# A change to a kernel

A Trainium2 kernel in raw Bass. Each change is traced through the code before it is run; then its result is given, and at the end why.

## The inputs

From the reference program:

~~~python
D_MODEL = 2048
BATCH = 1
SEQ = 256
DEPTH = 2
CHUNK = 64
N_META = 16
Q_BLOCK = 128
N_MIXERS = 4
NORM_EPS = 1e-6
LN_EPS = 1e-5
SWA_HEADS = 32
SWA_KV_HEADS = 8
SWA_GROUP = SWA_HEADS // SWA_KV_HEADS
SWA_HEAD_DIM = D_MODEL // SWA_HEADS
SWA_WINDOW = 128
SWA_WINDOW_CHUNKS = SWA_WINDOW // CHUNK
DIFF_HEAD_DIM = 128
DIFF_HEADS = D_MODEL // (2 * DIFF_HEAD_DIM)
CONV_WIDTH = 31
MLA_HEADS = 16
MLA_Q_RANK = 512
MLA_KV_RANK = 512
MLA_NOPE_DIM = 128
MLA_ROPE_DIM = 64
MLA_V_DIM = 128
ROPE_THETA = 10000.0
D_FF = 4 * D_MODEL
N_SWA_LAYERS = (DEPTH + N_MIXERS - 1) // N_MIXERS
N_DIFF_LAYERS = (DEPTH + N_MIXERS - 2) // N_MIXERS
N_CONV_LAYERS = (DEPTH + N_MIXERS - 3) // N_MIXERS
N_MLA_LAYERS = (DEPTH + N_MIXERS - 4) // N_MIXERS
kernel_name = "hybrid_chunk_causal_interleaved_trunk"
~~~

The reference program's inputs, by name, type and shape:

~~~text
x: float32 [1, 256, 2048]
meta_tokens: float32 [16, 2048]
mix_pre_g: float32 [2, 2048]
mix_post_g: float32 [2, 2048]
ffn_pre_g: float32 [2, 2048]
ffn_post_g: float32 [2, 2048]
swa_w_in: float32 [1, 2048, 3072]
swa_sinks: float32 [1, 32]
swa_w_out: float32 [1, 2048, 2048]
diff_w_in: float32 [1, 2048, 6144]
diff_lam_q1: float32 [1, 128]
diff_lam_k1: float32 [1, 128]
diff_lam_q2: float32 [1, 128]
diff_lam_k2: float32 [1, 128]
diff_subln_g: float32 [1, 256]
diff_w_out: float32 [1, 2048, 2048]
conv_w_pw1: float32 [0, 2048, 4096]
conv_b_pw1: float32 [0, 4096]
conv_w_dw: float32 [0, 31, 2048]
conv_b_dw: float32 [0, 2048]
conv_ln_g: float32 [0, 2048]
conv_ln_b: float32 [0, 2048]
conv_w_pw2: float32 [0, 2048, 2048]
conv_b_pw2: float32 [0, 2048]
mla_w_in: float32 [0, 2048, 1088]
mla_q_norm_g: float32 [0, 512]
mla_kv_norm_g: float32 [0, 512]
mla_w_uq: float32 [0, 512, 3072]
mla_w_ukv: float32 [0, 512, 4096]
mla_w_out: float32 [0, 2048, 2048]
ffn_w1: float32 [2, 2048, 8192]
ffn_w2: float32 [2, 8192, 2048]
~~~

## The kernel

This version passes the check below. Parts that the changes do not touch are left out, as marked.

~~~python
from contextlib import ExitStack, contextmanager
import math
import numpy as np
import concourse.bass as bass
from concourse import mybir
from concourse.alu_op_type import AluOpType as ALU
F32 = mybir.dt.float32
F32R = mybir.dt.float32r
ACT = mybir.ActivationFunctionType
AX = mybir.AxisListType
P = 128
D = 2048
SEQ = 256
META = 16
L = META + SEQ
KC = D // P
# ... lines 17 to 19 left out
CHUNK = 64
NQ = SEQ // CHUNK
# ... lines 22 to 30 left out
SWA_WIN = 2 * CHUNK
SWA_KEYS = META + SWA_WIN
DIFF_HEADS = 8
PANEL = D // GW
BLOCKS = D_FF // D
G_SWA = 0
G_SWA_Q = G_SWA + KV_GROUPS
G_WOUT0 = G_SWA_Q + PANEL
G_FFN0 = G_WOUT0 + PANEL
G_DIFF = G_FFN0 + 2 * PANEL * BLOCKS
G_WOUT1 = G_DIFF + 3 * DIFF_HEADS
G_FFN1 = G_WOUT1 + PANEL
GROUPS = G_FFN1 + 2 * PANEL * BLOCKS
LAMBDA_INIT = 0.8 - 0.6 * math.exp(-0.3)
GAIN_LOADS = 4
SMALL_LOADS = 4 + 1 + 1
MIX_PRE, MIX_POST, FFN_PRE, FFN_POST = range(4)
ATT0, ATT1, AUX, STAT = 4, 5, 6, 7
SWA_N = [META + CHUNK] + [SWA_KEYS] * 3
SWA_OFF = [0, 80, 224, 368]
DIFF_N = [META + CHUNK * (c + 1) for c in range(NQ)]
DIFF_BANK = [ATT0, ATT1, ATT1, ATT0]
DIFF_OFF = [0, 0, DIFF_N[1], DIFF_N[0]]
DIFF_PAD = [META + P, META + P, META + 2 * P, META + 2 * P]
DIFF_AT = [0, 144, 288, 560]
DIFF_P = 832
H_BLOCKS = [(0, 1), (1, 2)] + [(c, c + 2) for c in range(2, KC, 2)]
Y_STEPS = PANEL + 1
BY_CHUNK = [(g, s) for s in range(UNITS) for g in range(2)]
# ... lines 60 to 66 stand in the diff
    def __init__(self, eng, sem):
        self.eng, self.sem, self.value, self.marks = eng, sem, 0, 0
    def mark(self, instruction):
        instruction.then_inc(self.sem, 1)
        self.value = self.value + 1
        self.marks += 1
    def wait(self):
        self.eng.wait_ge(self.sem, self.value)
    @contextmanager
    def turns(self, i, count, per):
        before, marks = self.value, self.marks
        self.value = before + i * per
        yield
        assert self.marks - marks == per, (self.marks - marks, per)
        self.value, self.marks = before + count * per, marks + count * per
def trunk(nc, a, out):
    ctx = ExitStack()
    with ctx:
        def sb(name, shape, dt=F32):
            return ctx.enter_context(nc.sbuf_tensor(name, shape, dt))
        def sem(name):
            return ctx.enter_context(nc.semaphore(name))
        ps = ctx.enter_context(nc.psum_tensor("ps", [P, 8, 512], F32))
        raw = sb("raw", [P, UNITS, UK, GW])
        w_hi = sb("w_hi", [P, UNITS, UK, GW], F32R)
        w_lo = sb("w_lo", [P, UNITS, UK, GW], F32R)
        h = sb("h", [P, KC, L])
        x_hi = sb("x_hi", [P, KC, L], F32R)
        x_lo = sb("x_lo", [P, KC, L], F32R)
# ... lines 96 to 108 left out
        fold = sb("fold", [P, CHUNK])
# ... lines 110 to 114 left out
        lam_exp = sb("lam_exp", [P, 2])
        map_sign = sb("map_sign", [P, 1])
# ... lines 117 to 154 left out
        coef = sb("coef", [P, NQ, CHUNK])
# ... lines 156 to 163 left out
        def swa_o(t, e):
            return ps[0:SWA_DH, ATT0 + t, :].rearrange("p (c e r) -> p c e r", c=NQ, e=2)[:, :, e, :]
        def swa_z(z, e, tile):
            return z[CHUNK * e:CHUNK * (e + 1), tile, META:L].rearrange("p o (c r) -> p (o c) r", c=NQ)
        def meta_o(e):
            return ps[0:SWA_DH, STAT, 2 * P:3 * P].rearrange("p (g e t r) -> p g e t r", g=2, e=2, t=2)[:, :, e, :, :]
        def meta_z(z, e, tiles):
            return z[CHUNK * e:CHUNK * (e + 1), tiles, 0:META].rearrange("p (g t) r -> p g t r", g=2)
# ... lines 172 to 190 left out
        cols_done = sem("cols_done")
        sinks_ready = sem("sinks_ready")
        cols_ready = sem("cols_ready")
        lam_ready = sem("lam_ready")
# ... lines 195 to 198 left out
        h_sq_ready = sem("h_sq_ready")
# ... lines 200 to 217 left out
        v_ready = sem("v_ready")
# ... lines 219 to 263 left out
        A = slice(0, L)
        @block.sync
        def _(sp):
# ... lines 267 to 274 left out
            def load_two(G, srcs, order):
                for i, (g, s) in enumerate(order):
                    if G == G_SWA and i == UNITS:
# ... lines 278 to 292 left out
            load_two(G_SWA, [swa_cols(D), swa_cols(D + GW)], BY_CHUNK)
            load(G_SWA + 2, swa_cols(D + 2 * GW))
            load(G_SWA + 3, swa_cols(D + 3 * GW))
# ... lines 296 to 330 left out
        def _(pool):
# ... lines 332 to 338 left out
            pool.affine_select(out=fold[:, :], in_=fold[:, :], compare_op=ALU.not_equal, fill=1.0,
                               base=0, pattern=[[-1, CHUNK]], channel_multiplier=1).then_inc(consts, 1)
            pool.wait_ge(consts, 5)
            pool.affine_select(out=fold[:, :], in_=fold[:, :], compare_op=ALU.not_equal, fill=1.0,
                               base=-CHUNK, pattern=[[-1, CHUNK]], channel_multiplier=1).then_inc(consts, 1)
            pool.memset(q[:, :], 0.0).then_inc(zeroed, 1)
            pool.memset(q_meta[:, :], 0.0).then_inc(zeroed, 1)
            pool.memset(p_win[:, :, 0, META + CHUNK:], 0.0).then_inc(zeroed, 1)
            pool.memset(p_keys[:, :, :, :], 0.0).then_inc(zeroed, 1)
            pool.memset(pt_mq[:, :], 0.0).then_inc(zeroed, 1)
            def h_sum(B):
                pool.wait_ge(h_sq_ready, KC * B + 2)
                pool.tensor_tensor(pre_sum[:, :], y[:, 0, :], y[:, 1, :], ALU.add).then_inc(summed, 1)
                for c in range(2, KC):
                    pool.wait_ge(h_sq_ready, KC * B + c + 1)
                    pool.wait_ge(summed, (KC - 1) * B + c - 1)
                    pool.tensor_tensor(pre_sum[:, :], pre_sum[:, :], y[:, c, :], ALU.add).then_inc(summed, 1)
                pool.wait_ge(summed, (KC - 1) * (B + 1))
# ... lines 357 to 378 left out
        def _(pe):
# ... lines 380 to 407 left out
            def group(G, parity, hi, lo, tok, ready=None, at=None):
                for s in range(UNITS):
                    unit(UNITS * G + s, s, G, s, parity, hi, lo, tok, ready)
                    for work in (at or {}).get(s, ()):
                        work()
# ... lines 413 to 417 left out
            def x_chunk(B):
                return lambda c: pe.wait_ge(x_ready, KC * B + c + 1)
            def pre_stat_sum(B, n=L):
                pe.wait_ge(pre_sum_ready, B + 1)
# ... lines 422 to 430 left out
                    src = sq if ended else sq_sum
                    last = pe.matmul(ps[:, STAT, 0:n], ones[:, :], src[:, m, tok], start=(m == 0 and not ended),
                                     stop=(m == GT - 1 and ended))
                if ended:
                    last.then_inc(post_stat, 1)
            pe.wait_ge(consts, 6)
            pe.wait_ge(gains_in, 16 * GAIN_LOADS)
            pe.transpose(ps[:, 0, 0:P], gain_rows[:, :], ident[:, :]).then_inc(cols_done, 1)
            def x_turn(chunks):
                for c in chunks:
                    half, c_half = c // (KC // 2), c % (KC // 2)
                    if c_half == 0:
                        pe.wait_ge(rows_in[half], 16 * 3)
                    if c >= 4:
                        pe.wait_ge(h_ready, c - 3)
                    b = 4 + c % 4
                    pe.transpose(ps[:, b, 0:META], meta_rows[half][:, P * c_half:P * (c_half + 1)],
                                 ident[0:META, 0:META])
                    for r in range(2):
                        last = pe.transpose(ps[:, b, META + P * r:META + P * (r + 1)],
                                            rows[:, r, P * c:P * (c + 1)], ident[:, :])
                    last.then_inc(turned, 1)
            def lambda_turn():
                pe.wait_ge(small_in, 16 * SMALL_LOADS)
                pe.wait_ge(h_ready, KC)
                pe.transpose(ps[:, ATT1, 0:6], lam_rows[:, :], ident[0:6, 0:6]).then_inc(cols_done, 1)
            def lambda_sums():
# ... lines 458 to 464 stand in the diff
                for w in range(3):
                    t0 = META + CHUNK * w
                    pe.transpose(ps[:, ATT0 + j, P * w:P * (w + 1)], src[:, t0:t0 + P], ident[:, :])
                last = pe.transpose(ps[:, ATT0 + j, 3 * P:4 * P], v_first[:, P * j:P * (j + 1)], ident[:, :])
                last.then_inc(v_turned, 1)
            def swa_scores(j, g):
                pe.wait_ge(q_ready, 2 * j + g + 1)
                n = 4 * j + 2 * g
                if not isinstance(n, int) or n > 0:
                    pe.wait_ge(o_ready, n)
                k0 = (2 * j + g) * L
                for t in range(2):
                    for c in range(NQ):
                        qc = q[:, P * (NQ * t + c):P * (NQ * t + c + 1)]
                        keys = [(0, SWA_N[c])] if c < 2 else [(0, META), (META + CHUNK * (c - 1), SWA_WIN)]
                        col = SWA_OFF[c]
                        for at, nk in keys:
                            last = pe.matmul(ps[:, ATT0 + t, col:col + nk], qc, k_all[:, bass.ds(k0 + at, nk)],
                                             start=True, stop=True)
                            col += nk
                    last.then_inc(s_done, 1)
            def meta_scores(j):
                for g in range(2):
                    last = pe.matmul(ps[:, STAT, META * g:META * (g + 1)], q_meta[:, :],
                                     k_all[:, bass.ds((2 * j + g) * L, META)], start=True, stop=True)
                last.then_inc(ms_done, 1)
            def swa_turn(n):
                for t in range(2):
                    pe.wait_ge(pn_ready, n + t + 1)
                    for c in range(NQ):
                        last = pe.transpose(ps[:, ATT0 + t, P * c:P * (c + 1)], p_win[:, t, c, META:], ident[:, :])
# ... lines 496 to 500 left out
            def swa_values(j, g):
# ... lines 502 to 504 left out
                for t in range(2):
                    pe.wait_ge(pt_win_ready, n + t + 1)
                    pe.sem_inc(begun, 1)
                    for c in range(NQ):
                        cols = slice(P * c, P * (c + 1))
                        o = ps[0:SWA_DH, ATT0 + t, cols]
                        dv = slice(SWA_DH * g, SWA_DH * (g + 1))
                        pe.matmul(o, vz[:, c, dv], pt_keys[:, t, :],
                                  start=True, stop=False)
                        win = slice(P * max(c - 1, 0) + SWA_DH * g, P * max(c - 1, 0) + SWA_DH * (g + 1))
                        last = pe.matmul(o, vw[:, win], pt_win[:, t, cols], start=False, stop=True)
                    last.then_inc(pv_done, 1)
            def meta_turn(j):
                pe.wait_ge(mpn_ready, j + 1)
                pe.transpose(ps[0:META, STAT, P:2 * P], p_meta[:, :], ident[:, :]).then_inc(mpt_done, 1)
            def meta_values(j):
                pe.wait_ge(mpt_ready, j + 1)
                pe.sem_inc(begun, 1)
                for g in range(2):
                    last = pe.matmul(ps[0:SWA_DH, STAT, 2 * P + CHUNK * g:2 * P + CHUNK * (g + 1)],
                                     vz[:, 0, SWA_DH * g:SWA_DH * (g + 1)],
                                     pt_mq[:, CHUNK * g:CHUNK * (g + 1)], start=True, stop=True)
                last.then_inc(mpv_done, 1)
            def first(j):
                return {0: [lambda: swa_scores(j, 0)], 2: [lambda: swa_turn(4 * j)],
                        3: [lambda: swa_values(j, 0)]}
            def second(j):
                return {0: [lambda: swa_scores(j, 1), lambda: meta_scores(j)],
# ... lines 533 to 542 stand in the diff
            with pe.Fori(1, SWA_PAIRS) as j:
                group(G_SWA_Q + 2 * j, 0, x_hi, x_lo, A, at=second(j - 1))
                group(G_SWA_Q + 2 * j + 1, 1, x_hi, x_lo, A, at=first(j))
            def panel(G, hi, lo, tok, ready=None, order=None, at=None):
                if order:
                    two_groups(G, order, hi, lo, tok, ready, at)
                else:
                    group(G, 0, hi, lo, tok, ready)
                    group(G + 1, 1, hi, lo, tok)
                with pe.Fori(1, PANEL // 2 - 1) as i:
                    group(G + 2 * i, 0, hi, lo, tok)
                    group(G + 2 * i + 1, 1, hi, lo, tok)
                group(G + PANEL - 2, 0, hi, lo, tok)
            def mlp(G, layer, tok, B, p):
                n = tok.stop - tok.start
                def z_chunk(b):
                    z0 = PANEL * (BLOCKS * layer + b)
                    return lambda c: pe.wait_ge(z_ready, z0 + c // GT + 1) if c % GT == 0 else None
                def blocks(b, ready=None, order=None, at=None):
                    G1 = G + 2 * PANEL * b
                    panel(G1, x_hi, x_lo, tok, ready, order, at)
                    group(G1 + PANEL - 1, 1, x_hi, x_lo, tok)
                    panel(G1 + PANEL, z_hi, z_lo, tok, z_chunk(b))
                blocks(0, x_chunk(B), BY_CHUNK, {6: [lambda: pre_stat_sum(B, n)]})
                group(G + 2 * PANEL - 1, 1, z_hi, z_lo, tok)
                with pe.Fori(1, BLOCKS - 1) as b:
                    blocks(b)
                    group(G + 2 * PANEL * b + 2 * PANEL - 1, 1, z_hi, z_lo, tok)
# ... lines 571 to 582 left out
            panel(G_WOUT0, z_hi, z_lo, A, z_parts, LATE_LAST, at)
            last_group(G_WOUT0 + PANEL - 1, A, 0)
            mlp(G_FFN0, 0, A, 1, 1)
# ... lines 586 to 594 left out
            def diff_scores(hd):
                pe.wait_ge(dq_ready, hd + 1)
                for m in range(2):
                    half = slice(CHUNK * m, CHUNK * (m + 1))
                    for c in range(NQ):
                        last = pe.matmul(ps[half, DIFF_BANK[c], DIFF_OFF[c]:DIFF_OFF[c] + DIFF_N[c]],
                                         dq[:, m, CHUNK * c:CHUNK * (c + 1)],
                                         k[:, m, 0:DIFF_N[c]], start=True, stop=True)
                last.then_inc(ds_done, 1)
            def diff_turn(hd):
                pe.wait_ge(coef_ready, hd + 1)
                for c in range(NQ):
                    cols = slice(CHUNK * c, CHUNK * (c + 1))
# ... lines 608 to 610 left out
                    last = pe.matmul(ps[0:META, ATT0, cols], p_diff[:, at:at + META], coef[:, c, :],
                                     start=True, stop=True)
                    if c >= 2:
                        last = pe.matmul(ps[:, ATT0, GW + CHUNK * (c - 2):GW + CHUNK * (c - 1)],
# ... lines 615 to 617 left out
            def diff_values(hd):
# ... lines 619 to 621 left out
                for f in range(2):
# ... lines 623 to 626 left out
                    last = pe.matmul(ps[:, STAT, SEQ * f + 2 * CHUNK:SEQ * (f + 1)], v[:, 1, cols],
                                     pt_win[:, 1, 0:2 * CHUNK], start=False, stop=True)
                last.then_inc(dpv_done, 1)
            def diff_stat(hd):
                pe.wait_ge(o_sq_ready, hd + 1)
                for f in range(2):
                    last = pe.matmul(ps[:, ATT0, 0:SEQ], ones[:, :], o_sq[:, f, :], start=(f == 0), stop=(f == 1))
                last.then_inc(o_stat, 1)
            pe.wait_ge(pads_zeroed, 2)
            two_groups(G_DIFF, BY_CHUNK, x_hi, x_lo, A, x_chunk(2), {6: [lambda: pre_stat_sum(2)]})
            first = lambda hd: {0: [lambda: diff_scores(hd)], 2: [lambda: diff_turn(hd)], 3: [lambda: diff_values(hd)]}
            second = lambda hd: {0: [lambda: diff_stat(hd)]}
            def head(hd, o, at=None):
                G = G_DIFF + 2 + 3 * hd
                group(G, o, x_hi, x_lo, X, at=at)
                group(G + 1, 1 - o, x_hi, x_lo, A, at=first(hd))
                group(G + 2, o, x_hi, x_lo, A, at={**second(hd), 1: [lambda: dv_turn(hd + 1)]})
# ... lines 644 to 648 left out
            group(G_DIFF + 2 + 3 * hd, 1, x_hi, x_lo, X)
# ... lines 650 to 658 left out
                if n >= 4:
                    pe.wait_ge(out_ready, n - 3)
                for i in range(4):
                    last = pe.transpose(ps[:, n % 4, P * i:P * (i + 1)],
                                        h[:, 4 * c4 + i, META + P * r:META + P * (r + 1)], ident[:, :])
                last.then_inc(out_turned, 1)
        @block.scalar
        def _(act):
            own = Tally(act, sca)
            def split_hi(G, s):
                act.wait_ge(landed[s], 16 * (G + 1))
                if not isinstance(G, int) or G > 0:
                    act.wait_ge(units_used, UNITS * (G - 1) + s + 1)
                act.activation(w_hi[:, s], raw[:, s], ACT.Copy).then_inc(hi_ready, 1)
            def slot(G, at=None, following=UNITS):
                for s in range(UNITS):
                    if s < following:
                        split_hi(G + 1, s)
                    for work in (at or {}).get(s, ()):
                        work()
            def two_slots(G, at):
                slot(G, at)
                slot(G + 1, {i - UNITS: work for i, work in at.items()})
            def x_split(B, c, gain):
                act.wait_ge(h_ready, KC * B + c + 1)
                act.activation(x_hi[:, c, :], h[:, c, :], ACT.Copy,
                               scale=gains[:, gain + c:gain + c + 1]).then_inc(x_hi_ready, 1)
# ... lines 686 to 698 stand in the diff
                               scale=1.0 / D).then_inc(pre_std, 1)
            eps_norm = eps[:, 0:1]
            eps_ln = eps[:, 1:2]
            for i, name in enumerate(("mix_pre_g", "mix_post_g", "ffn_pre_g", "ffn_post_g")):
                act.dma_start(gain_rows[2 * KC * i:2 * KC * (i + 1), :],
                              a[name].rearrange("l (c p) -> (l c) p", p=P)).then_inc(gains_in, 16)
            act.wait_ge(eps_ready, 3)
            use_table(ACT.Sqrt)
            act.wait_ge(cols_ready, 1)
            operand(0, G_SWA, column(MIX_PRE, 0, 0))
            def swa_exp(n):
                for t in range(2):
                    act.wait_ge(neg_ready, n + t + 1)
                    for c in range(NQ):
                        act.activation(p_win[:, t, c, 0:SWA_N[c]],
                                       ps[:, ATT0 + t, SWA_OFF[c]:SWA_OFF[c] + SWA_N[c]], ACT.Exp,
                                       bias=neg[:, t, c:c + 1], scale=SWA_DH ** -0.5,
                                       accum_out=total[:, t, c:c + 1])
                    act.activation(e_sink[:, t, :], neg[:, t, :], ACT.Exp,
                                   bias=sink_at(n, t)).then_inc(p_ready, 1)
            def sink_at(n, t):
                return sink[:, bass.ds(n + t, 1)]
            def meta_exp(j):
                act.wait_ge(mneg_ready, j + 1)
                for g in range(2):
                    half = slice(CHUNK * g, CHUNK * (g + 1))
                    act.activation(p_meta[half, :], ps[half, STAT, META * g:META * (g + 1)], ACT.Exp,
                                   bias=mq[half, 2:3], scale=SWA_DH ** -0.5, accum_out=mq[half, 3:4])
                act.activation(mq[:, 4:5], mq[:, 2:3], ACT.Exp,
                               bias=sink_meta[:, bass.ds(j, 1)]).then_inc(mp_ready, 1)
            def swa_pt_keys(i):
                act.wait_ge(pk_done, i + 1)
                act.activation(pt_keys[:, :, :], ps[:, AUX, 0:2 * P].rearrange("p (t r) -> p t r", t=2),
                               ACT.Copy).then_inc(pt_keys_ready, 1)
            def swa_o_hi(n):
                for t in range(2):
                    act.wait_ge(pv_done, n + t + 1)
                    for e in range(2):
                        last = act.activation(swa_z(z_hi, e, bass.ds(n + t, 1)), swa_o(t, e), ACT.Copy)
                    last.then_inc(o_hi_ready, 1)
            def meta_o_hi(j):
                act.wait_ge(mpv_done, j + 1)
                for e in range(2):
                    last = act.activation(meta_z(z_hi, e, bass.ds(4 * j, 4)), meta_o(e), ACT.Copy)
                last.then_inc(mo_hi_ready, 1)
            def first(j):
                n = 4 * j
                return {0: [lambda: swa_exp(n)], 2: [lambda: swa_pt_keys(2 * j)], 3: [lambda: swa_o_hi(n)]}
            def second(j):
                n = 4 * j + 2
# ... lines 749 to 760 stand in the diff
                slot(G_SWA_Q + 2 * j + 1, first(j))
            def y_square(p, i, gain):
                act.wait_ge(y_ready, Y_STEPS * p + i + 1)
                act.activation(sq[:, :, :], y[:, bass.ds(GT * i, GT), :], ACT.Square).then_inc(y_sq_ready, 1)
                act.wait_ge(y_sq_ready, Y_STEPS * p + i + 1)
                for m in range(GT):
                    y_gain(bass.ds(GT * i + m, 1), bass.ds(gain + GT * i + m, 1))
            def y_gain(chunk, at):
                act.activation(y[:, chunk, :], y[:, chunk, :], ACT.Copy, scale=gains[:, at]).then_inc(y_gained, 1)
            def final_panel(G, p, gain, following=UNITS - 1, at=None):
                if at is not None:
                    two_slots(G, {**at, FIRST_DONE + 1: [lambda: y_square(p, 0, gain)]})
                    y_square(p, 1, gain)
                with act.Fori(2 if at is not None else 0, PANEL - 1) as i:
                    slot(G + i)
                    y_square(p, i, gain)
                slot(G + PANEL - 1, following=following)
                use_table(ACT.Sqrt)
                for m in range(GT):
                    act.wait_ge(y_ready, Y_STEPS * p + PANEL + m)
                    act.activation(sq[:, m, :], y[:, KC - GT + m, :], ACT.Square).then_inc(y_sq_ready, 1)
                act.wait_ge(y_sq_ready, Y_STEPS * (p + 1))
                for m in range(GT):
                    c = KC - GT + m
                    y_gain(slice(c, c + 1), slice(gain + c, gain + c + 1))
            def post_root(p, tok):
                act.wait_ge(post_stat, p + 1)
# ... lines 788 to 790 left out
            def mlp(G, layer, p, B, n, gain, following=UNITS - 1):
                def hidden(b, i):
                    act.wait_ge(relu_ready, PANEL * (BLOCKS * layer + b) + i + 1)
                    own.mark(act.activation(sq[:, :, :], relu[:, :, :], ACT.Square))
                    own.wait()
# ... lines 796 to 801 left out
                slot(G + 1, {0: [lambda: pre_root(B, n)], 1: [lambda: hidden(0, 0)]})
# ... lines 803 to 812 left out
            def boundary(B, G, p, gain):
                post_root(p, A if p < 2 else X)
                operand(B, G, gain)
# ... lines 816 to 819 left out
            def diff_exp(hd):
                act.wait_ge(dneg_ready, hd + 1)
                for c in range(NQ):
                    last = act.activation(p_diff[:, DIFF_AT[c]:DIFF_AT[c] + DIFF_N[c]],
                                          ps[:, DIFF_BANK[c], DIFF_OFF[c]:DIFF_OFF[c] + DIFF_N[c]], ACT.Exp,
# ... lines 825 to 827 left out
            def diff_pt_meta(hd):
                act.wait_ge(dt_done, hd + 1)
                act.activation(pt_meta[:, :], ps[0:META, ATT0, 0:SEQ], ACT.Copy)
                act.activation(pt_win[:, 1, 0:2 * CHUNK], ps[:, ATT0, SEQ:SEQ + 2 * CHUNK],
                               ACT.Copy).then_inc(dt_meta_ready, 1)
            def diff_square(hd):
                act.wait_ge(dpv_done, hd + 1)
                act.activation(o_sq, ps[:, STAT, :].rearrange("p (f t) -> p f t", f=2),
                               ACT.Square).then_inc(o_sq_ready, 1)
            def diff_root(hd):
                act.wait_ge(o_stat, hd + 1)
                act.activation(std[:, 0:SEQ], ps[:, ATT0, 0:SEQ], ACT.Sqrt, bias=eps_ln,
# ... lines 840 to 843 left out
            slot(G_DIFF + 1, {0: [lambda: pre_root(2), lambda: use_table(ACT.Exp)]})
            first = lambda hd: {0: [lambda: diff_exp(hd), lambda: use_table(ACT.Sqrt)], 2: [lambda: diff_pt_meta(hd)],
                                3: [lambda: diff_square(hd)]}
            second = lambda hd: {0: [lambda: diff_root(hd), lambda: use_table(ACT.Exp), lambda: diff_o_hi(hd)]}
# ... lines 848 to 864 left out
        def _(dve):
            own = Tally(dve, vec)
            def split_lo(G, s):
                dve.wait_ge(hi_ready, UNITS * G + s + 1)
                dve.tensor_tensor(w_lo[:, s], raw[:, s], w_hi[:, s].bitcast(F32), ALU.subtract).then_inc(lo_ready, 1)
            def slot(G, ended=None, at=None, following=UNITS):
                for s in range(UNITS):
                    if s == UNITS - 1 and ended:
                        group_done(G)
                        ended()
                    if s < following:
                        split_lo(G + 1, s)
                    for work in (at or {}).get(s, ()):
                        work()
# ... lines 879 to 891 left out
            def x_lo_split(B, c, gain):
                dve.wait_ge(x_hi_ready, KC * B + c + 1)
                dve.scalar_tensor_tensor(x_lo[:, c, :], h[:, c, :], gains[:, gain + c:gain + c + 1],
                                         x_hi[:, c, :].bitcast(F32), ALU.mult, ALU.subtract).then_inc(x_ready, 1)
            def pre_inverse(B):
                dve.wait_ge(pre_std, B + 1)
                own.mark(dve.reciprocal(rstd[:, :], std[:, :]))
                own.wait()
# ... lines 900 to 902 left out
            own.mark(dve.memset(map_sign[:, :], 1.0))
            dve.wait_ge(cols_done, 1)
            dve.tensor_copy(gains[:, :], ps[:, 0, 0:P]).then_inc(cols_ready, 1)
            for c in range(KC + 1):
                if c < KC:
                    dve.wait_ge(turned, c + 1)
                    dve.tensor_copy(h[:, c, :], ps[:, 4 + c % 4, 0:L]).then_inc(h_ready, 1)
                if c:
                    x_lo_split(0, c - 1, column(MIX_PRE, 0, 0))
                    for u in FIRST_SPLITS.get(c - 1, ()):
                        split_lo(u // UNITS, u % UNITS)
            def sinks():
                dve.wait_ge(cols_done, 2)
                dve.tensor_copy(lam_cols[:, :], ps[:, ATT1, 0:6]).then_inc(cols_ready, 1)
                dve.wait_ge(cols_ready, 2)
                own.mark(dve.tensor_scalar(sub_gain[:, :], lam_cols[:, 4:6], 1.0 - LAMBDA_INIT, None, ALU.mult))
                dve.tensor_tensor(lam_prod[:, :], lam_cols[:, 0:4:2], lam_cols[:, 1:4:2], ALU.mult).then_inc(cols_ready, 1)
                dve.wait_ge(small_in, 16 * SMALL_LOADS)
                for e in range(2):
                    half = slice(CHUNK * e, CHUNK * (e + 1))
                    own.mark(dve.tensor_copy(sink[half, :], sink_rows[half, e:2 * KC:2]))
                dve.wait_ge(consts, 6)
                own.mark(dve.tensor_reduce(chunk_rows[:, :], ident[:, :].rearrange("p (c k) -> p c k", c=NQ)[:, :, 0:META],
                                           AX.X, ALU.add))
                own.mark(dve.tensor_reduce(row_tile[:, :], ident[:, :].rearrange("p (a t b) -> p t a b", a=4, t=2),
                                           AX.XY, ALU.add))
                own.wait()
                for g in range(2):
                    for e in range(2):
                        r = slice(32 * (2 * g + e), 32 * (2 * g + e) + 32)
                        of_tile = [sink_rows[r, 4 * g + 2 * t + e:2 * KC:8] for t in range(2)]
                        own.mark(dve.tensor_scalar(sink_part[r, :], of_tile[0], row_tile[r, 0:1], None, ALU.mult))
                        own.wait()
                        own.mark(dve.scalar_tensor_tensor(sink_meta[r, :], of_tile[1], row_tile[r, 1:2],
# ... lines 937 to 945 stand in the diff
                    for e in range(2):
                        dst = k_heads[CHUNK * e:CHUNK * (e + 1), 4 * i + g:4 * i + g + 3:2, :]
                        last = dve.tensor_tensor(dst, ps[src, 2 * i:2 * i + 2, 0:L],
                                                 rstd[src, :].unsqueeze(1).broadcast_to([CHUNK, 2, L]), ALU.mult)
                last.then_inc(k_ready, 1)
                free(k_ready, i + 1)
            def v_out(i):
                first_v = v_first.rearrange("p (j c k) -> p j c k", j=SWA_PAIRS, c=NQ)[:, 2 * i:2 * i + 2]
                wide = [P, 2, NQ, META_PAD]
                dve.tensor_tensor(first_v, ps[:, 2 * i:2 * i + 2, 0:META_PAD].unsqueeze(2).broadcast_to(wide),
                                  rstd[:, 0:META_PAD].unsqueeze(1).unsqueeze(1).broadcast_to(wide), ALU.mult)
                scaled((relu, sq)[i][:, :, :], i, A).then_inc(v_out_ready, 1)
                free(v_out_ready, i + 1)
            def free(made, value):
                dve.wait_ge(made, value)
                dve.sem_inc(drained, 1)
            def q_out(i, parity):
                for e in range(2):
                    half = slice(CHUNK * e, CHUNK * (e + 1))
                    src = ps[half, 2 * parity:2 * parity + 2, :]
                    qm = q_meta[half, CHUNK * parity:CHUNK * (parity + 1)].rearrange("p (e t r) -> p t e r", e=2, t=2)
                    dve.tensor_tensor(qm[:, :, e, :], src[:, :, 0:META],
                                      rstd[half, 0:META].unsqueeze(1).broadcast_to([CHUNK, 2, META]), ALU.mult)
                    for t in range(2):
                        last = dve.tensor_tensor(qz[half, t, :, e, :],
                                                 src[:, t, META:L].rearrange("p (c r) -> p c r", c=NQ),
                                                 rstd[half, META:L].rearrange("p (c r) -> p c r", c=NQ), ALU.mult)
                last.then_inc(q_ready, 1)
                free(q_ready, i + 1)
            def v_turn_out(j):
                dve.wait_ge(v_turned, j + 1)
                dve.tensor_copy(v_wins[:, 3 * P * j:3 * P * (j + 1)], ps[:, ATT0 + j, 0:3 * P])
                dve.tensor_copy(v_meta[:, P * j:P * (j + 1)], ps[:, ATT0 + j, 3 * P:4 * P]).then_inc(v_ready, 1)
            def swa_max(n):
                for t in range(2):
                    dve.wait_ge(s_done, n + t + 1)
                    b = ATT0 + t
                    dve.tensor_reduce(mx[:, t, 0:1], ps[:, b, 0:SWA_N[0]], AX.X, ALU.max)
                    own.mark(dve.tensor_reduce(mx[:, t, 1:NQ],
                                               ps[:, b, SWA_N[0]:].rearrange("p (c k) -> p c k", k=SWA_KEYS),
                                               AX.X, ALU.max))
                    own.wait()
                    own.mark(dve.tensor_scalar(top[:, t, :], mx[:, t, :], SWA_DH ** -0.5,
                                               sink[:, bass.ds(n + t, 1)], ALU.mult, ALU.max))
                    own.wait()
                    dve.tensor_scalar(neg[:, t, :], top[:, t, :], -1.0, None, ALU.mult).then_inc(neg_ready, 1)
            def meta_max(j):
                dve.wait_ge(ms_done, j + 1)
                for g in range(2):
                    half = slice(CHUNK * g, CHUNK * (g + 1))
                    own.mark(dve.tensor_reduce(mq[half, 0:1], ps[half, STAT, META * g:META * (g + 1)], AX.X, ALU.max))
                own.wait()
                own.mark(dve.tensor_scalar(mq[:, 1:2], mq[:, 0:1], SWA_DH ** -0.5,
                                           sink_meta[:, bass.ds(j, 1)], ALU.mult, ALU.max))
                own.wait()
                dve.tensor_scalar(mq[:, 2:3], mq[:, 1:2], -1.0, None, ALU.mult).then_inc(mneg_ready, 1)
            def swa_norm(n):
                for t in range(2):
                    dve.wait_ge(p_ready, n + t + 1)
                    own.mark(dve.tensor_tensor(denom[:, t, :], total[:, t, :], e_sink[:, t, :], ALU.add))
                    own.wait()
                    own.mark(dve.reciprocal(inv[:, t, :], denom[:, t, :]))
                    own.wait()
# ... lines 1009 to 1013 left out
            def meta_norm(j):
                dve.wait_ge(mp_ready, j + 1)
                own.mark(dve.tensor_tensor(mq[:, 5:6], mq[:, 3:4], mq[:, 4:5], ALU.add))
                own.wait()
                own.mark(dve.reciprocal(mq[:, 6:7], mq[:, 5:6]))
                own.wait()
                dve.tensor_scalar(p_meta[:, :], p_meta[:, :], mq[:, 6:7], None, ALU.mult).then_inc(mpn_ready, 1)
            def swa_pt_win(n):
                for t in range(2):
                    dve.wait_ge(pt_done, n + t + 1)
                    dve.tensor_copy(pt_win[:, t, :], ps[:, ATT0 + t, :]).then_inc(pt_win_ready, 1)
            def meta_pt(j):
                dve.wait_ge(mpt_done, j + 1)
                dve.tensor_copy(pt_mq[0:META, :], ps[0:META, STAT, P:2 * P]).then_inc(mpt_ready, 1)
            def swa_o_lo(n):
                for t in range(2):
                    dve.wait_ge(o_hi_ready, n + t + 1)
                    for e in range(2):
                        tile = bass.ds(n + t, 1)
                        last = dve.tensor_tensor(swa_z(z_lo, e, tile), swa_o(t, e), swa_z(z_hi, e, tile).bitcast(F32),
                                                 ALU.subtract)
                    last.then_inc(o_ready, 1)
            def meta_o_lo(j):
                dve.wait_ge(mo_hi_ready, j + 1)
                for e in range(2):
                    tiles = bass.ds(4 * j, 4)
                    last = dve.tensor_tensor(meta_z(z_lo, e, tiles), meta_o(e), meta_z(z_hi, e, tiles).bitcast(F32),
                                             ALU.subtract)
                last.then_inc(mo_ready, 1)
            def first(j):
                n = 4 * j
                return {0: [lambda: swa_max(n), lambda: swa_norm(n)], 2: [lambda: swa_pt_win(n)],
                        3: [lambda: swa_o_lo(n)]}
            def second(j):
                n = 4 * j + 2
                return {0: [lambda: swa_max(n), lambda: meta_max(j), lambda: swa_norm(n), lambda: meta_norm(j)],
                        2: [lambda: swa_pt_win(n), lambda: meta_pt(j)], 3: [lambda: swa_o_lo(n), lambda: meta_o_lo(j)]}
            dve.wait_ge(zeroed, 5)
            slot(G_SWA + 1, lambda: k_out(1),
                 {0: [lambda: pre_inverse(0), lambda: first_done(G_SWA), lambda: k_out(0)]})
# ... lines 1054 to 1059 stand in the diff
            with dve.Fori(1, SWA_PAIRS) as j, own.turns(j - 1, SWA_PAIRS - 1, SWA_STEPS):
                slot(G_SWA_Q + 2 * j, lambda: q_out(2 * j, 0), second(j - 1))
                slot(G_SWA_Q + 2 * j + 1, lambda: q_out(2 * j + 1, 1), first(j))
            def y_sum(p, i):
                dve.wait_ge(y_sq_ready, Y_STEPS * p + i + 1)
                own.wait()
                own.mark(dve.tensor_tensor(sq_sum[:, :, :], sq_sum[:, :, :], sq[:, :, :], ALU.add))
                own.wait()
                dve.sem_inc(y_sum_ready, 1)
            def tiles_of(i):
                return bass.ds(GT * i, GT)
            def columns(tok):
                return tok.stop - tok.start
            def final_panel(G, p, tok, add, following=UNITS - 1, at=None):
                def y_out(i, parity):
                    dst, src = y[:, tiles_of(i), tok], ps[:, 2 * parity:2 * parity + 2, 0:columns(tok)]
                    if add:
                        dve.tensor_tensor(dst, dst, src, ALU.add).then_inc(y_ready, 1)
                    else:
                        dve.tensor_copy(dst, src).then_inc(y_ready, 1)
                    free(y_ready, Y_STEPS * p + i + 1)
                own.mark(dve.memset(sq_sum[:, :, :], 0.0))
                if at is not None:
                    two_slots(G, lambda: (y_out(0, 0), y_sum(p, 0)), lambda: y_out(1, 1), at)
                    y_sum(p, 1)
                start = 1 if at is not None else 0
                with dve.Fori(start, PANEL // 2 - 1) as i, own.turns(i - start, PANEL // 2 - 1 - start, 2):
                    for o in range(2):
# ... lines 1088 to 1091 left out
                def last_tiles():
                    dve.wait_ge(tile_done, p + 1)
                    for m in range(GT):
# ... lines 1095 to 1097 left out
                        if add:
                            dve.tensor_tensor(dst, dst, src, ALU.add).then_inc(y_ready, 1)
# ... lines 1100 to 1104 left out
            def boundary(B, G, p, pre, tok):
                def operand(c0, c1):
                    for c in range(c0, c1):
                        x_lo_split(B, c, pre)
# ... lines 1109 to 1111 left out
                own.mark(dve.reciprocal(rpost[:, tok], std[:, tok]))
                own.wait()
                n = columns(tok)
                for b, (c0, c1) in enumerate(H_BLOCKS):
                    some = slice(c0, c1)
                    dve.wait_ge(y_gained, KC * p + c1)
                    own.mark(dve.tensor_tensor(y[:, some, tok], y[:, some, tok],
                                               rpost[:, tok].unsqueeze(1).broadcast_to([P, c1 - c0, n]), ALU.mult))
                    if pre is not None and b:
                        operand(*H_BLOCKS[b - 1])
                    own.wait()
                    dve.tensor_tensor(h[:, some, tok], h[:, some, tok], y[:, some, tok],
                                      ALU.add).then_inc(h_ready, c1 - c0)
                if pre is not None:
                    operand(*H_BLOCKS[-1])
            def mlp(G, layer, p, B, tok, following):
# ... lines 1128 to 1133 left out
                def z_split(b, i):
                    dve.wait_ge(z_hi_ready, number(b, i))
                    dve.tensor_tensor(z_lo[:, tiles_of(i), :], sq[:, :, :], z_hi[:, tiles_of(i), :].bitcast(F32),
                                      ALU.subtract).then_inc(z_ready, 1)
# ... lines 1138 to 1144 left out
                def down(b):
                    G2 = G + 2 * PANEL * b + PANEL
                    def y_add(i, parity):
                        dst, src = y[:, tiles_of(i), tok], ps[:, 2 * parity:2 * parity + 2, 0:n]
                        if isinstance(b, int) and b == 0:
                            own.mark(dve.tensor_copy(dst, src))
                        else:
                            own.mark(dve.tensor_tensor(dst, dst, src, ALU.add))
                        own.wait()
# ... lines 1154 to 1157 left out
                slot(G + 1, lambda: up_out(number(0, 1), 1),
                     {0: [lambda: pre_inverse(B), lambda: first_done(G), lambda: up_out(number(0, 0), 0)],
# ... lines 1160 to 1168 left out
            final_panel(G_WOUT0, 0, A, False, at=second(SWA_PAIRS - 1))
            boundary(1, G_FFN0, 0, column(FFN_PRE, 0, 0), A)
            mlp(G_FFN0, 0, 1, 1, A, UNITS - 1)
            boundary(2, G_DIFF, 1, column(MIX_PRE, 1, 0), A)
# ... lines 1173 to 1179 left out
            def diff_max(hd):
# ... lines 1181 to 1184 left out
                own.mark(last)
                own.wait()
                dve.tensor_scalar(neg[:, 0, :], mx[:, 0, :], -(P ** -0.5), None, ALU.mult).then_inc(dneg_ready, 1)
            def diff_coef(hd):
                dve.wait_ge(dp_ready, hd + 1)
                own.mark(dve.reciprocal(inv[:, 0, :], total[:, 0, :]))
                own.wait()
                for c in range(NQ):
                    last = dve.tensor_scalar(coef[:, c, :], fold[:, :], inv[:, 0, c:c + 1], map_sign[:, 0:1],
# ... lines 1194 to 1198 left out
            def diff_norm(hd):
                dve.wait_ge(o_std, hd + 1)
                own.mark(dve.reciprocal(o_inv, std[:, 0:SEQ]))
                own.wait()
# ... lines 1203 to 1206 left out
            def diff_o_lo(hd):
                dve.wait_ge(do_hi_ready, hd + 1)
                dve.tensor_tensor(z_lo[:, bass.ds(2 * hd, 2), X], o_norm, z_hi[:, bass.ds(2 * hd, 2), X].bitcast(F32),
                                  ALU.subtract).then_inc(do_ready, 1)
            slot(G_DIFF + 1, lambda: tiles_out(k, 1, A, dk_ready, 1),
                 {0: [lambda: pre_inverse(2), lambda: first_done(G_DIFF), lambda: tiles_out(vt, 0, A, dvt_ready, 1)]})
            first = lambda hd: {0: [lambda: diff_max(hd), lambda: diff_coef(hd)], 2: [lambda: diff_pt_win(hd)]}
            second = lambda hd: {0: [lambda: diff_norm(hd), lambda: diff_o_lo(hd)]}
            def head(hd, o, at=None):
                G = G_DIFF + 2 + 3 * hd
                slot(G, lambda: tiles_out(dq, o, X, dq_ready, hd + 1), at)
                slot(G + 1, lambda: tiles_out(vt, 1 - o, A, dvt_ready, hd + 2), first(hd))
                slot(G + 2, lambda: tiles_out(k, o, A, dk_ready, hd + 2), {**second(hd), 1: [lambda: dv_out(hd + 1)]})
# ... lines 1220 to 1246 left out
~~~

## The check

Each version is built for the chip and then run in the instruction-level simulator with its race detector on. The run must end, and the outputs must be finite and agree with the reference within bounds. A version can fail by a data race, a semaphore race, a deadlock, NaN or inf, wrong values, a read of memory that it has not written, or a refusal by the build. The simulator fills memory that was never written with NaN and refuses most reads of bytes that still belong to an earlier tile.

## Change 1, to the kernel above

~~~diff
--- before.py
+++ after.py
@@ -60,7 +60,7 @@
 LATE_LAST = [(g, s) for g in range(2) for s in range(UNITS - 1)] + [(0, UNITS - 1), (1, UNITS - 1)]
 FIRST_DONE = 6
 SPLITS = {3: [3], 7: [4], 11: [5, 6], 15: [7]}
-FIRST_SPLITS = {5: [0], 7: [1], 9: [2], 11: [3], 13: [4], 15: [5, 6, 7]}
+FIRST_SPLITS = {3: [0], 6: [1], 8: [2], 10: [3], 12: [4], 15: [5, 6, 7]}
 def column(which, layer, c):
     return which * 2 * KC + layer * KC + c
 class Tally:
@@ -458,7 +458,7 @@
                 pe.wait_ge(cols_ready, 3)
                 pe.wait_ge(h_ready, KC)
                 pe.matmul(ps[:, ATT0, 0:2], ones[:, :], lam_prod[:, :], start=True, stop=True).then_inc(cols_done, 1)
-            x_turn(range(0, 10))
+            x_turn(range(0, 8))
             def v_turn(j):
                 pe.wait_ge(v_out_ready, j // 2 + 1)
                 src = v_tiles(j)
@@ -533,10 +533,10 @@
                         2: [lambda: swa_turn(4 * j + 2), lambda: meta_turn(j)],
                         3: [lambda: swa_values(j, 1), lambda: meta_values(j)]}
             two_groups(G_SWA, BY_CHUNK, x_hi, x_lo, A, x_chunk(0), {
-                0: [lambda: x_turn(range(10, 12))], 1: [lambda: x_turn(range(12, 16))],
+                0: [lambda: x_turn(range(8, 11))], 1: [lambda: x_turn(range(11, 14))], 2: [lambda: x_turn(range(14, 16))],
                 6: [lambda: pre_stat_sum(0)], 7: [lambda_turn]})
-            group(G_SWA + 2, 0, x_hi, x_lo, A, at={0: [lambda_sums]})
-            group(G_SWA + 3, 1, x_hi, x_lo, A, at={1: [lambda: v_turn(0)], 2: [lambda: v_turn(1)]})
+            group(G_SWA + 2, 0, x_hi, x_lo, A, at={3: [lambda_sums]})
+            group(G_SWA + 3, 1, x_hi, x_lo, A, at={1: [lambda: pe.wait_ge(lam_ready, 1), lambda: v_turn(0)], 2: [lambda: v_turn(1)]})
             group(G_SWA_Q, 0, x_hi, x_lo, A, at={1: [lambda: v_turn(2)], 2: [lambda: v_turn(3)]})
             pe.wait_ge(v_ready, SWA_PAIRS)
             group(G_SWA_Q + 1, 1, x_hi, x_lo, A, at=first(0))
@@ -686,13 +686,17 @@
             def operand(B, G, gain):
                 for c in range(KC):
                     x_split(B, c, gain)
-                    h_square(c)
+                    if B == 0:
+                        h_square(c, c + 1)
+                    for c0, c1 in H_BLOCKS:
+                        if B and c1 == c + 1:
+                            h_square(c0, c1)
                     for u in (SPLITS if B else FIRST_SPLITS).get(c, ()):
                         split_hi(G + u // UNITS, u % UNITS)
             def use_table(func):
                 act.activation(table[:, 0:1], table[:, 1:2], func)
-            def h_square(c):
-                act.activation(y[:, c, :], h[:, c, :], ACT.Square).then_inc(h_sq_ready, 1)
+            def h_square(c0, c1):
+                act.activation(y[:, c0:c1, :], h[:, c0:c1, :], ACT.Square).then_inc(h_sq_ready, c1 - c0)
             def pre_root(B, n=L):
                 act.wait_ge(pre_stat, B + 1)
                 act.activation(std[:, L - n:L], ps[:, STAT, 0:n], ACT.Sqrt, bias=eps_norm,
@@ -749,12 +753,12 @@
                 return {0: [lambda: swa_exp(n), lambda: meta_exp(j)], 2: [lambda: swa_pt_keys(2 * j + 1)],
                         3: [lambda: swa_o_hi(n), lambda: meta_o_hi(j)]}
             slot(G_SWA + 1, {0: [lambda: pre_root(0), lambda: use_table(ACT.Exp)]})
+            slot(G_SWA + 2)
             act.wait_ge(cols_done, 3)
             act.activation(lam_exp[:, :], ps[:, ATT0, 0:2], ACT.Exp).then_inc(lam_ready, 1)
-            act.wait_ge(sinks_ready, 1)
-            slot(G_SWA + 2)
             slot(G_SWA + 3)
             slot(G_SWA_Q)
+            act.wait_ge(sinks_ready, 1)
             slot(G_SWA_Q + 1, first(0))
             with act.Fori(1, SWA_PAIRS) as j:
                 slot(G_SWA_Q + 2 * j, second(j - 1))
@@ -937,9 +941,6 @@
                                                           sink_part[r, :], ALU.mult, ALU.add))
                 own.wait()
                 dve.sem_inc(sinks_ready, 1)
-                dve.wait_ge(lam_ready, 1)
-                own.mark(dve.scalar_tensor_tensor(map_sign[CHUNK:P, :], lam_exp[CHUNK:P, 1:2], -LAMBDA_INIT,
-                                                  lam_exp[CHUNK:P, 0:1], ALU.add, ALU.subtract))
             def k_out(i):
                 for g in range(2):
                     src = slice(CHUNK * g, CHUNK * (g + 1))
@@ -1054,6 +1055,10 @@
             sinks()
             slot(G_SWA + 2, lambda: v_out(0))
             slot(G_SWA + 3, lambda: v_out(1), {1: [lambda: v_turn_out(0)], 2: [lambda: v_turn_out(1)]})
+            dve.wait_ge(lam_ready, 1)
+            own.wait()
+            own.mark(dve.scalar_tensor_tensor(map_sign[CHUNK:P, :], lam_exp[CHUNK:P, 1:2], -LAMBDA_INIT,
+                                              lam_exp[CHUNK:P, 0:1], ALU.add, ALU.subtract))
             slot(G_SWA_Q, lambda: q_out(0, 0), {1: [lambda: v_turn_out(2)], 2: [lambda: v_turn_out(3)]})
             slot(G_SWA_Q + 1, lambda: q_out(1, 1), first(0))
             SWA_STEPS = 21
~~~

### Trace

1. The hunks in diff order.
 - `FIRST_SPLITS`: the first weight units are split after other x chunks (ACT `split_hi`, DVE `split_lo`).
 - `x_turn(range(0, 8))`: eight opening transposes instead of ten, banks 4 to 7, semaphores `turned` and `h_ready`.
 - `two_groups` at-map: the remaining turns go after steps 0, 1 and 2. `lambda_sums` (bank 4) moves from key 0 to key 3 of G_SWA+2. PE gains a `lam_ready` wait before `v_turn(0)`.
 - ACT `operand` and `h_square`: blocks from `H_BLOCKS` when B>0, with `h_sq_ready` raised by the block length.
 - ACT: `slot(G_SWA + 2)` precedes `lam_exp`; the `sinks_ready` wait moves to before `slot(G_SWA_Q + 1)`.
 - DVE: the `lam_ready` wait and the `map_sign` write leave `sinks()` and go after `slot(G_SWA + 3)`.

2. Shape of the opening. The line defining UNITS is left out. `BY_CHUNK` with keys up to 7, eight listed splits, `FIRST_DONE = 6`, and `following=UNITS - 1` with `SPLITS` starting at unit 3 all fit UNITS = 4, so four chunks per unit. Steps 0 and 1 then consume chunks 0-3, steps 2 and 3 chunks 4-7, steps 4 and 5 chunks 8-11, steps 6 and 7 chunks 12-15. The body of `two_groups` is left out; `at` keys are taken as step numbers.

3. Can the later transposes starve a step? Step 0 needs `x_ready` 4 and unit 0. ACT splits unit 0 after `x_split(0, 3, ...)`. DVE runs `split_lo` in its iteration c=4, after copying h chunk 4, which needs `turned` 5. PE issued turns 0 to 7 first; turn 7 waits for `h_ready` 4, from DVE iteration 3. Step 0 is reachable.
 - After step 0, turns 8, 9, 10 wait for `h_ready` 5, 6, 7. DVE iterations 4 to 6 need only `turned` 7 at most. `rows_in[1]` is waited for at c=8.
 - Step 1 needs unit 1, split at 6, so DVE iteration 7 and `turned` 8: issued.
 - Turns 11, 12, 13 need `h_ready` 8, 9, 10, so `turned` 10: issued.
 - Step 2 needs `x_ready` 8 and unit 2, split at 8, so DVE iteration 9 and `turned` 10.
 - Turns 14, 15 need `h_ready` 11, 12, so `turned` 12: issued. All sixteen are out before step 3.

4. What of the reused weight slots? Unit 4 is `split_hi(G + 1, 0)`, which waits for `units_used` 1. ACT reaches it at c=12, after `x_split` of chunk 12. Step 0 completes with only chunks 0-3, so no cycle. DVE meets unit 4 in iteration 13, needing `turned` 14, issued after step 1. Step 4 then has `x_ready` 12 and unit 4. Units 5, 6, 7 at c=15 wait for `units_used` 2, 3, 4, and steps 1 to 3 rest on units 1 to 3. Step 3's unit is split at 10. Both engines still go through u = 0..7 in order, so `hi_ready >= UNITS*G+s+1` names the right unit. The sync lines around `i == UNITS` are left out and cannot be traced.

5. Do transposes between matmuls of an open accumulation harm it? The Trainium skill's PSUM page says a first matmul clears bits over the whole 2 KiB bank in the quadrants written. The G_SWA sums sit in `ps[:, 2 * i:2 * i + 2, ...]`, banks 0 to 3, while turns use banks 4 to 7. Different banks, so partial sums survive. Before bank b is rewritten, `h_ready >= c-3` counts the copy of chunk c-4, its previous tenant. `pre_stat_sum` uses bank 7 after `pre_sum_ready`, which follows the squares of every chunk, hence the copy of chunk 15.

6. `lambda_sums` against its readers. It waits for `cols_ready` 3, raised in `sinks()` before `slot(G_SWA + 2)` on DVE, and writes bank 4 columns 0:2. ACT now runs `slot(G_SWA + 2)` first: four `split_hi(G_SWA + 3, s)`, each needing `units_used` of unit s of G_SWA+2. PE runs those four units and then key 3, raising `cols_done` 3. ACT then makes `lam_exp`. The removed DVE wait had kept `v_turn(0)` off bank 4 through `v_out_ready`. Is that protection lost? `pe.wait_ge(lam_ready, 1)` now stands directly ahead of `v_turn(0)`, and `.then_inc(lam_ready, 1)` sits on the ACT read itself. Bank 4 is guarded on completion. `v_turn(1)` writes bank 5, whose `lam_cols` copy was counted in `cols_ready` 2.

7. Could that wait close a ring? PE stalls after unit 1 of G_SWA+3 until ACT finishes `lam_exp`; from PE, ACT needs only units of G_SWA+2 and `cols_done` 3, both earlier on PE. DVE in `slot(G_SWA + 2)` needs ACT's splits and `group_done(G_SWA + 2)`, also before the stall. DVE's `v_turn_out(0)` waits for PE, which depends on nothing later from DVE. ACT goes on to `slot(G_SWA + 3)` after `lam_ready` is raised. No ring exists. The Exp table chosen in `slot(G_SWA + 1)` suits `lam_exp`; the slots between are Copy activations.

8. `map_sign`. The memset is marked on `own`; the moved code waits for `lam_ready`, calls `own.wait()`, and writes partitions 64-127 of `map_sign`. That orders the write after the memset and the read of `lam_exp` after ACT. The mark happens once, before `own.turns` takes `before = self.value`, so the 21 marks per trip are unchanged. Its reader, `diff_coef`, comes after many `own.wait()` calls on later totals. Operands, shapes and engine are those of the removed line.

9. `sinks_ready`. ACT reads `sink` in `swa_exp(0)` and `sink_meta` later, in `meta_exp`. The wait now precedes `slot(G_SWA_Q + 1, first(0))`, the first holder of such a read. DVE raises it after `own.wait()`, so the writes have landed.

10. Block squares. For B>0, c=0 gives (0,1), c=1 gives (1,2), c=3 gives (2,4), up to c=15 with (14,16): sixteen counts in all. `h_square(c0, c1)` follows `x_split(c)`, whose wait is KC*B+c1, so both chunks of h are written and DVE's reads of `y[:, some]` for that block are done before ACT overwrites y. Pool's wait of KC*B+c+1 for the first chunk of a pair is met at the pair's increment, after both squares. Does DVE wait on a square inside `boundary`? Its printed waits there are `y_gained` and `x_hi_ready`, the latter raised by `x_split` ahead of the square; no cycle. Slices `y[:, c0:c1, :]` and `h[:, c0:c1, :]` have equal shapes.

11. Weighing. No printed line yields a fault. The riskiest access is PE's `v_turn(0)` write of bank 4 after ACT's late read; `pe.wait_ge(lam_ready, 1)` closes it. Residual doubt lies in the unprinted `two_groups` and sync loading code. The forecast is that the version will pass.

Verdict before the run: it passes the check (chance of passing: 90 in 100).

### Result

The version passed the check.

## Why change 1 passed

A near version failed with a data race:

~~~text
PsumBankConflict: PSUM bank conflict (core 0): Activation READ(ps) and the earlier DVE READ(ps) both use PSUM bank 4, partitions 0-31, and nothing orders them: the earlier instruction is DVE instruction #83 and engine Activation is only synchronized with DVE instructions through #79.
Prior Instruction I-15190 : DVE TensorCopy out=[dt.float32@y_set+2176:[[4352, 128], [1, 128]]] in=[dt.float32@ps_set+2432:[[4096, 128], [1, 128]]]  update:S[v_ready]++1
Current Instruction I-13440 : ACT Activation wait:S[cols_done]>=3 out=[dt.float32@lam_exp_set:[[2, 128], [1, 2]]] in=[dt.float32@ps_set+2048:[[4096, 128], [1, 2]], 0, 1, 0] func=ActivationFunctionType.Exp  update:S[lam_ready]++1
~~~

From that version to this one:

~~~diff
--- before.py
+++ after.py
@@ -536,6 +536,6 @@
                 0: [lambda: x_turn(range(8, 11))], 1: [lambda: x_turn(range(11, 14))], 2: [lambda: x_turn(range(14, 16))],
                 6: [lambda: pre_stat_sum(0)], 7: [lambda_turn]})
-            group(G_SWA + 2, 0, x_hi, x_lo, A)
-            group(G_SWA + 3, 1, x_hi, x_lo, A, at={0: [lambda_sums], 1: [lambda: v_turn(0)], 2: [lambda: v_turn(1)]})
+            group(G_SWA + 2, 0, x_hi, x_lo, A, at={3: [lambda_sums]})
+            group(G_SWA + 3, 1, x_hi, x_lo, A, at={1: [lambda: pe.wait_ge(lam_ready, 1), lambda: v_turn(0)], 2: [lambda: v_turn(1)]})
             group(G_SWA_Q, 0, x_hi, x_lo, A, at={1: [lambda: v_turn(2)], 2: [lambda: v_turn(3)]})
             pe.wait_ge(v_ready, SWA_PAIRS)
@@ -754,10 +754,10 @@
                         3: [lambda: swa_o_hi(n), lambda: meta_o_hi(j)]}
             slot(G_SWA + 1, {0: [lambda: pre_root(0), lambda: use_table(ACT.Exp)]})
-            act.wait_ge(sinks_ready, 1)
             slot(G_SWA + 2)
-            slot(G_SWA + 3)
             act.wait_ge(cols_done, 3)
             act.activation(lam_exp[:, :], ps[:, ATT0, 0:2], ACT.Exp).then_inc(lam_ready, 1)
+            slot(G_SWA + 3)
             slot(G_SWA_Q)
+            act.wait_ge(sinks_ready, 1)
             slot(G_SWA_Q + 1, first(0))
             with act.Fori(1, SWA_PAIRS) as j:
~~~

Most easily broken was PSUM bank 4. ACT reads `ps[:, ATT0, 0:2]` for `lam_exp`. PE's `v_turn(0)` rewrites that bank, and DVE's `v_turn_out(0)` reads it. The change removes `dve.wait_ge(lam_ready, 1)` from `sinks()`, which had held back `v_out(0)` and so `v_turn(0)`.

The deciding line is `pe.wait_ge(lam_ready, 1)`, placed directly before `v_turn(0)`. The ACT read raises `lam_ready` on completion, PE then writes, and DVE's copy waits on `v_turned`.

In the near version `v_turn(0)` lacked that wait, and ACT did `slot(G_SWA + 3)` before the read, waiting only for `cols_done` 3. The message names the pair: I-13440, the `lam_exp` read at offset 2048, and I-15190, the copy at 2432 that raises `v_ready`. ACT was synchronized with DVE only through #79, while the copy is #83. That PE's write could also overwrite columns 0:2 before ACT reads them follows from the code, but the message does not name it.

The rule comes from the message: two engines' reads of one bank and the same partitions need an order. The Trainium skill's PSUM page agrees, counting ScalarE reads against VectorE reads as a collision. Moving the ACT read ahead of `slot(G_SWA + 3)`, whose last splits need units that PE uses after `v_turn(0)`, lets the wait be met without a ring. No chip run is shown.

The trace in hindsight. The forecast was right. Steps 6 and 7 decided it: `lam_ready` guards PE's write, and `v_turn_out(0)` follows PE, which also orders the DVE read the near message names.

Step 1 is false in "eight opening transposes instead of ten": `x_turn` issues three transposes per chunk, so 24 instead of 30. Step 10 is false in "Its printed waits there are `y_gained` and `x_hi_ready`": `boundary` also prints `own.wait()`, which waits for DVE's own marks, so its conclusion stands.

Step 2 inferred UNITS = 4, and steps 3 and 4 took `at` keys as step numbers, both over left-out lines. The pass settles that the sync loads and `two_groups` neither deadlock nor race in the simulator.

To carry over. When a wait is moved later on one engine, list each engine that touches the PSUM bank it indirectly guarded, readers included, and check that every two different engines that share a quadrant of the bank are still ordered, as completion semaphores do here.
